# A change to a kernel

A Trainium2 kernel in raw Bass. Each change is traced through the code before it is run; then its result is given, and at the end why.

## The inputs

From the reference program:

~~~python
D_MODEL = 1024
BATCH = 1
SEQ = 512
DEPTH = 2
N_MIXERS = 2
PLE_DIM = 256
ATT_HEADS = 16
ATT_HEAD_DIM = 64
ATT_WIDTH = ATT_HEADS * ATT_HEAD_DIM
QUERY_BLOCK = 128
REC_HEADS = 8
REC_KEY_DIM = 128
REC_VAL_DIM = 128
REC_WIDTH = REC_HEADS * REC_KEY_DIM
REC_VWIDTH = REC_HEADS * REC_VAL_DIM
CHUNK = 64
N_ATT_LAYERS = (DEPTH + 1) // 2
N_REC_LAYERS = DEPTH // 2
EPS = 1e-6
DEPTH_2 = 1
GRID_W = 64
F32 = jnp.float32
HY_WIDTH = D_MODEL // 4
NA_HEAD_DIM = 64
NA_WIDTH = D_MODEL // 2
NA_HEADS = NA_WIDTH // NA_HEAD_DIM
POOL_WIDTH = D_MODEL // 4
POOL_WINDOWS = (2, 4, 8, 16)
POOL_GROUPS = len(POOL_WINDOWS)
POOL_GROUP_DIM = POOL_WIDTH // POOL_GROUPS
IN_WIDTH = 3 * HY_WIDTH + 3 * NA_WIDTH + POOL_WIDTH
SHORT_CONV = 3
FILTER_EMB = 33
FILTER_BANDS = (FILTER_EMB - 1) // 2
FILTER_HIDDEN = 64
DECAY_FAST = 0.3
DECAY_SLOW = 1.5
DECAY_TARGET = 1e-2
NA_KH_MAX = 8
NA_KW = 16
N_EXPERTS = 16
EC_CAPACITY = 2
EXPERT_FF = 2 * D_MODEL
_drawn_inputs = setup_inputs
def setup_inputs(seed=0):
    out = dict(first_inputs(seed))
    for name, value in second_inputs(seed + 1).items():
        if name != "x":
            out[name + "_2"] = value
    return out
def setup_inputs(seed=0):
    import zlib
    import numpy as np
    out = dict(_drawn_inputs(seed))
    spreads = {}
    factors = {'norm1_g_2': 3.758,
     'hy_short_b_2': 5.734,
     'hy_f_b1_2': 7.269,
     'hy_f_b2_2': 6.978,
     'hy_f_freq_2': 8.0,
     'na_rpb_2': 8.0,
     'mix_norm_g_2': 5.281,
     'norm2_g_2': 6.831,
     'final_g_2': 2.952}
    for name, (base, spread) in spreads.items():
        noise = np.random.default_rng([zlib.crc32(name.encode()), seed]).standard_normal(out[name].shape)
        drawn = base * np.exp(spread * noise) if base else spread * noise
        out[name] = __import__('jax').numpy.asarray(drawn.astype(out[name].dtype))
    for name, factor in factors.items():
        out[name] = (out[name] * factor).astype(out[name].dtype)
    return out
~~~

## The kernel

This version passes the check below. Parts that the changes do not touch are left out, as marked.

~~~python
from contextlib import ExitStack
import numpy as np
import concourse.bass as bass
from concourse import mybir
F32 = mybir.dt.float32
I32 = mybir.dt.int32
ALU = mybir.AluOpType
ACT = mybir.ActivationFunctionType
AX = mybir.AxisListType.X
P = 128
T = 512
TT = T // P
# ... lines 13 to 27 left out
NEG = -1.0e30
MAGIC = 12582912.0
TWO_PI_HI = 6.28125
TWO_PI_LO = 0.0019353071795864769
PI_IN = 3.1415925
def constants():
    ident = np.eye(P, dtype=np.float32)
    causal = np.zeros((P, T), np.float32)
    r = np.arange(P)
    causal[:, T - P:] = np.where(r[None, :] > r[:, None], NEG, 0.0)
    reset = np.ones((P, T), np.float32)
    reset[:, ::P] = 0.0
    col = 8 * (np.arange(P) // 64) + np.arange(P) % 8
    def window(first_query, first_key, keys):
        query, key = first_query + col[:, None], first_key + np.arange(keys)[None, :]
        start = np.clip(query - 8, 0, GW - 16)
        return np.where((key >= start) & (key < start + 16), 0.0, NEG).astype(np.float32)
    window = np.concatenate([window(16, 8, 32), window(0, 0, 24), window(48, 40, 24)], axis=1)
    slots = np.broadcast_to(np.arange(1, CAP + 1, dtype=np.float32), (P, CAP))
    slot = (np.arange(P) % CAP + 1).astype(np.float32)[:, None]
    table = np.concatenate([ident, causal, reset, window, slots, slot], axis=1)
    masks = np.zeros((P, LEVELS, 2, P // 2), np.int32)
    for level in range(LEVELS):
        half = 1 << level
        t = np.arange(P // 2)
        for odd in range(2):
            s = P - 1 - r if odd else r
            left = (s // half) % 2 == 0
            block = s // (2 * half)
            masks[:, level, odd, :] = left[:, None] & (block[:, None] == (t // half)[None, :])
    n = np.arange(T, dtype=np.float64)
    token = np.concatenate([256 * (i // 2) + 2 * np.arange(P) + i % 2 for i in range(TT)])
    half_freq = np.arange(T // 2) + 0.5
    angle = np.pi * np.outer(token, half_freq) / T
    dft = np.stack([np.cos(angle), np.sin(angle)])
    angle = np.pi * np.outer(half_freq, np.concatenate([np.arange(0, T, 2), np.arange(1, T, 2)])) / T
    inverse = np.stack([np.cos(angle), np.sin(angle)]) / T
    lin = np.linspace(0.0, 1.0, T)
    bands = np.linspace(1e-4, 15.0, 16)
    ang = 2.0 * np.pi * n / T
    z = np.concatenate([lin[None, :], np.cos(bands[:, None] * ang), -np.sin(bands[:, None] * ang)])
    deltas = np.abs(np.linspace(np.log(1e-2) / 0.3, np.log(1e-2) / 1.5, 256))
    decay = np.exp(-lin[:, None] * deltas[None, :])
    decay = np.concatenate([decay, decay], axis=1)[token]
    inv = np.zeros((256, T), np.float32)
    for g, w in enumerate((2, 4, 8, 16)):
        lo, hi = np.clip(n - w // 2, 0, T), np.clip(n + w // 2, 0, T)
        inv[64 * g:64 * g + 64] = (1.0 / (hi - lo)).astype(np.float32)
    f = lambda a: np.ascontiguousarray(a, dtype=np.float32)
    return {"table": f(table), "masks": masks.reshape(P, -1), "dft": f(dft), "inverse": f(inverse), "filter_z": f(z),
            "decay": f(decay), "inv_count": f(inv)}
class Ledger:
    def __init__(self, jobs, banks, by_act, by_dve):
        self.jobs, self.banks = jobs, banks
        self.drain_sem = {"act": by_act, "dve": by_dve}
        self.index = {name: j for j, (name, _) in enumerate(jobs)}
        assert len(self.index) == len(jobs)
        self.total = {"act": 0, "dve": 0}
        self.rank, self.reader = {}, {}
        for name, who in jobs:
            self.total[who] += 1
            self.rank[name], self.reader[name] = self.total[who], who
    def bank(self, name):
        return self.banks[self.index[name] % len(self.banks)]
    def nth(self, name):
        return self.index[name] + 1
    def drained(self, name):
        return self.drain_sem[self.reader[name]], self.rank[name]
    def reused(self, name):
        return self.index[name] >= len(self.banks)
    def freed(self, name):
        return self.drained(self.jobs[self.index[name] - len(self.banks)][0])
# ... lines 100 to 106 stand in the diff
    WEIGHT_SUMS += [("out", _layer, n) for n in (3, 2, 1, 4)] + [("gate", _layer, n) for n in (3, 2, 4, 1)]
    ROW_SUMS += [(_tag, _layer, n) for _tag in ("out", "gate") for n in (1, 3, 2, 4)]
    if _layer == 0:
        WEIGHT_SUMS += [("i1", 0, n) for n in (1, 2, 4, 3)]
        ROW_SUMS += [("i1", 0, n, t) for n in (1, 2, 4, 3) for t in range(2)]
FIRST_HEADS = [("f1", 0), ("f1", 1), ("q1", 0), ("q1", 1), ("f1", 2), ("g1", 0), ("g1", 1)]
def before_state(h):
    return [("q1", h + 2)] if h + 2 < RH else [("g1", 3 if h == RH - 2 else 5)]
def after_output(h):
    if h + 3 < RH:
        return [("f1", h + 3)]
    return {RH - 3: [("g1", 2)], RH - 2: [("g1", 4)], RH - 1: [("g1", 6), ("g1", 7)]}[h]
COLUMNS = [("hy", 4), ("pool", 0), ("hy", 0), ("hy", 2)] + [("qk", m) for m in range(NH // 2)]
EARLY = 4
SPECTRA = [(tag, j, part) for tag in ("H", "Z") for j in range(2) for part in range(2)]
def psum_jobs():
    def rows(name, first, second):
        yield (*name, 0), first
        yield (*name, 1), second
    def pre(n, i):
        yield from rows(("u", n, i), "dve", "dve")
    def row_part(tag, p):
        for t in range(2):
            yield (tag, p, t), ("act" if p in (1, 4) else "dve")
    def row_ending():
        yield ("i1", 1, 0), "act"
        yield from pre(1, 2)
        yield ("i1", 1, 1), "act"
        yield from row_part("i1", 2)
        yield from pre(1, 3)
        for p in (4, 6, 5, 3, 7):
            yield from row_part("i1", p)
    def row_joint(tag, layer, p):
        for t in range(2):
            yield (tag, layer, p, t), ("act" if p == 1 or (tag == "gate" and p == 4) else "dve")
    def tail(layer, middle=()):
        def turned(i):
            yield from rows(("h", layer, i), "act", "dve")
        def ple(i):
            yield from rows(("ple", layer, i), "dve", "dve")
        for p in (1, 2, 6, 5, 3, 7):
            yield from row_joint("out", layer, p)
        out, gate = list(row_joint("out", layer, 4)), list(row_joint("gate", layer, 2))
        yield from turned(0)
        yield out[0]
        yield from turned(1)
        yield out[1]
        yield from row_joint("gate", layer, 1)
        yield gate[0]
        yield from turned(2)
        yield gate[1]
        yield from turned(3)
        for p in (4, 6, 5):
            yield from row_joint("gate", layer, p)
        yield from middle
        yield from row_joint("gate", layer, 3)
        yield from ple(0)
        yield from ple(1)
        yield from row_joint("gate", layer, 7)
        for i in range(2):
            yield from pre(layer + 1, i)
            yield from ple(2 + i)
        if layer == 0:
            yield from row_ending()
            return
        yield ("cols", 0, "e"), "act"
        yield from pre(layer + 1, 2)
        yield ("cols", 1, "e"), "act"
        yield from pre(layer + 1, 3)
        yield ("cols", 2, "e"), "act"
        yield ("cols", 3, "e"), "act"
    yield from pre(0, 0)
# ... lines 179 to 187 left out
    for m in range(KT + 1):
        if m < KT and m % 2 == 0:
            yield from joint("q0", m // 2)
            yield from joint("k0", m // 2)
# ... lines 192 to 201 left out
        if m < KT:
            if ("g0", m // 2) not in JOINTS:
                yield ("g0s", m), "act"
            elif m % 2 == 0:
                yield from joint("g0", m // 2)
# ... lines 207 to 331 left out
def two_blocks(nc, a, out):
    ctx = ExitStack()
    with ctx:
# ... lines 335 to 338 left out
        arena = sb("arena", 49152)
# ... lines 340 to 352 left out
        q0, k0 = [cut(40960 + T * n, T) for n in range(2)], [cut(41984 + T * n, T) for n in range(2)]
        key_bias, masked_bias = [cut(43008 + T * n, T) for n in range(2)], [cut(44032 + T * n, T) for n in range(2)]
        g0 = [cut(45056 + 512 * n, T) for n in range(2)]
# ... lines 356 to 430 left out
        pscale = cols[:, 91:93]
        gain_rows = cols[:, 83:91]
        gain_u = [cols[:, 0:8], cols[:, 8:16], cols[:, 16:24], cols[:, 24:32]]
        gain_mix = cols[:, 32:40]
        hyw = [cols[:, 40 + 6 * n:46 + 6 * n] for n in range(4)]
        skip = cols[:, 64:66]
        lb0, lb1 = cols[:, 66:74], cols[:, 74:82]
        rgain = cols[:, 82:83]
        small = sb("small", 352)
        ss, rstd = small[:, 0:12], small[:, 12:24]
        mx = small[:, 24:32]
        mx_last = small[:, 200:208]
        nmx = small[:, 32:40]
        rs = small[:, 40:48]
        rinv = small[:, 48:52]
        lw = [small[:, 52 + 8 * n:60 + 8 * n] for n in range(5)]
        eb1 = small[:, 92:96]
        aff = small[:, 96:160]
        pos = small[:, 284:348]
        rmax, rsumr = small[:, 224:228], small[:, 228:232]
        top8 = small[0:NE, 232:240]
        mean, root = small[:, 240:252], small[:, 252:264]
        minus_half, inv_256, inv_512 = small[:, 264:265], small[:, 265:266], small[:, 266:267]
        affs = [small[:, 267:271], small[:, 348:352]]
        tile_ss, tile_mean, tile_rstd, tile_tmp = [small[:, c:c + 12] for c in (272, 160, 172, 184)]
        ranks = sb("ranks", 56)
        counts, place_of = ranks[:, 0:48].rearrange("p (e i n) -> p e i n", e=2, i=TT), ranks[:, 48:56]
        wfl = sb("wfl", KT * AH)
        w_small = wfl[:, :].rearrange("p (k n) -> p k n", k=KT)
        bf = sb("bf", 1)
        fpar = sb("fpar", 3)
        row = sb("row", D)
        poolw = sb("poolw", 2 * P)
        fw = sb("fw", 64 + 64)
        banks = [ctx.enter_context(nc.psum_tensor(f"bank{n}", [P, T], F32)) for n in range(8)]
        filled, by_act, by_dve = sem("filled"), sem("drained_act"), sem("drained_dve")
        led = Ledger(list(psum_jobs()), banks, by_act, by_dve)
        nth, drained = led.nth, led.drained
        dve_step, forget_logs = sem("dve_step"), sem("forget_logs")
        x_loaded, tab_loaded = [sem(f"x_loaded{i}") for i in range(TT)], sem("tab_loaded")
        const_loaded, forget_loaded = sem("const_loaded"), sem("forget_loaded")
        mean_set, root_set, half_set = sem("tile_mean_set"), sem("tile_root_set"), sem("minus_half_set")
        y_squared, h_squared = sem("y_squared"), sem("h_squared")
        h_mixed, h_done = sem("h_mixed"), sem("h_done")
        misc = sem("misc_loaded")
        scaled = sem("rows_scaled")
        slabs, slab_turn = {}, {}
        def slab(name, src, kt, n, at, after, follows=None):
            if follows is None:
                slabs[name] = (src, kt, n, at, after, sem("_".join(str(x) for x in ("loaded", *name))))
                slab_turn[name] = 1
            else:
                slabs[name] = (src, kt, n, at, after, slabs[follows][-1])
                slab_turn[name] = slab_turn[follows] + 1
        def slab_landed(name):
            return slabs[name][-1], 16 * slab_turn[name]
        def w_cols(w, c0, n):
            return w[:, c0:c0 + n].rearrange("(k p) n -> p k n", p=P)
        def half_slabs(tag, w, places, after, c0=0, follows=None):
            for s in range(2):
                slab((*tag, s), w_cols(w, c0 + 512 * s, 512), KT, 512, places[s], after[s],
                     None if follows is None else (*follows, s))
        wa, wr, wi = a["att_w_in"], a["rec_w_in"], a["w_in_2"]
        p_cols = lambda layer: a["ple_w_proj"][layer].rearrange("(k p) n -> p k n", p=P)
        half_slabs(("v0",), wa, (4096, 8192), (None, None), 2 * D)
        joint_loaded = {}
        for s in range(4):
            for n, (tag, c0) in enumerate((("q0", 0), ("k0", D), ("g0", 3 * D))):
                if s < 2:
                    joint_loaded[tag, s] = sem(f"joint_{tag}_{s}")
                for half in range(2):
                    slabs[(tag, s, half)] = (w_cols(wa, c0 + 512 * half + P * s, P), KT, P,
# ... lines 503 to 509 stand in the diff
            slab((tag, pair), w_cols(wr, c0, 256), KT, 256, at, after, (tag, pair - 2) if pair >= 2 and (tag, pair) != ("g1", 3) else None)
        half_slabs(("i1",), wr, (4096, 8192), (("out", 0, 4, 1), ("gate", 0, 5, 1)), 2 * D, ("v0",))
        rec_slab("f1", 0, 32768, TT)
        rec_slab("q1", 0, 34816, TT)
        rec_slab("f1", 1, 4096, ("i1", 7, 1))
        rec_slab("g1", 0, 6144, ("i1", 7, 1))
        rec_slab("q1", 1, 32768, ("f1", 1))
        rec_slab("f1", 2, 34816, ("q1", 1))
        rec_slab("q1", 2, 4096, ("f1", 3))
        rec_slab("f1", 3, 6144, ("g1", 1))
        rec_slab("q1", 3, 32768, ("q1", 3))
        rec_slab("g1", 1, 34816, ("f1", 5))
        rec_slab("g1", 2, 4096, ("q1", 5))
        rec_slab("g1", 3, 6144, ("f1", 7))
        half_slabs(("out", 1), a["rec_w_out"], (32768, 8192), (("g1", 3), ("o1", RH - 1)), 0, ("out", 0))
        half_slabs(("gate", 1), a["ple_w_gate"][1], (20480, 24576), (("o1", RH - 1),) * 2, 0, ("gate", 0))
        slab(("ple", 1), p_cols(1), 2, D, 36864, ("o1", RH - 1), ("ple", 0))
        rows_of = lambda x: x.rearrange("(k p) n -> p k n", p=P)
        slab(("decay",), rows_of(a["decay"]), TT, T, 32768, ("out", 1, 4, 1))
        for n in range(2):
            slab(("dft", n), rows_of(a["dft"][n]), TT, T // 2, 8192 + 1024 * n, ("out", 1, 4, 1))
        slab(("hy", 4), w_cols(wi, 512, 256), KT, 256, 16384, ("out", 1, 4, 1))
        slab(("pool", 0), w_cols(wi, 2304, 256), KT, 256, 18432, ("out", 1, 4, 1))
        slab(("hy", 0), w_cols(wi, 0, 256), KT, 256, 10240, ("out", 1, 4, 1))
        slab(("hy", 2), w_cols(wi, 256, 256), KT, 256, 40960, ("fh3", TT - 1))
        slab(("q2", 0), w_cols(wi, 768, 256), KT, 256, 24576, ("gate", 1, 7, 1))
        slab(("k2", 0), w_cols(wi, 1280, 256), KT, 256, 26624, ("gate", 1, 7, 1))
        slab(("v2", 0), w_cols(wi, 1792, 512), KT, 512, 20480, ("gate", 1, 7, 1))
        slab(("count",), rows_of(a["inv_count"]), 2, T, 45584, ("u", 2, 3, 1))
        slab(("bias",), None, NH, 256, 38912, ("cols", EARLY, "d"))
        slab(("q2", 1), w_cols(wi, 1024, 256), KT, 256, 20480, ("v2", 3))
        slab(("k2", 1), w_cols(wi, 1536, 256), KT, 256, 22528, ("v2", 3))
        slab(("out2", 0), w_cols(a["w_out_2"], 0, 512), KT, 512, 24576, ("cols", EARLY + 1, "d"))
        for n in range(2):
            slab(("inverse", n), rows_of(a["inverse"][n]), 2, T, 4096 + 1024 * n, ("cols", EARLY + 3, "d"))
        slab(("out2", 1), w_cols(a["w_out_2"], 512, 512), KT, 512, 20480, ("cols", EARLY + 3, "d"))
        weight_rank = {name: n + 1 for n, name in enumerate(WEIGHT_SUMS)}
        row_rank = {name: n + 1 for n, name in enumerate(ROW_SUMS)}
        def weights_summed(*name):
            return w_summed, weight_rank[name]
        def rows_added(*name):
            return rows_summed, row_rank[name]
        def row_weights(tag, layer):
            return [cut(slabs[(tag, layer, half)][3], KT, T) for half in range(2)]
        def quarter(x, k, late, t):
            return x[:, 4 * k:4 * k + 4, P * (2 * late + t):P * (2 * late + t) + P]
        def column_weights(engine, n):
            tag, m = COLUMNS[n]
            if tag != "qk":
                engine.wait_ge(*slab_landed((tag, m)))
                w = cut(slabs[(tag, m)][3], KT, 256)
                one, two = w[:, :, 0:P], w[:, :, P:2 * P]
            else:
                one, two = [cut(slabs[(x, m // 2)][3], KT, 256)[:, :, P * (m % 2):P * (m % 2) + P] for x in ("q2", "k2")]
                for x in ("q2", "k2"):
                    engine.wait_ge(*slab_landed((x, m // 2)))
            return one[:, 0:4], one[:, 4:8], two[:, 0:4], two[:, 4:8]
        def need_slab(pe, name):
            _, kt, n, at, _, _ = slabs[name]
            pe.wait_ge(*slab_landed(name))
            return cut(at, kt, n)
        def need_joint(engine, tag, j):
            engine.wait_ge(joint_loaded[tag, j % 2], 32 * (j // 2 + 1))
            return [cut(slabs[(tag, j, half)][3], KT, P) for half in range(2)]
        moe_filled, moe_act, moe_dve = sem("moe_filled"), sem("moe_drained_act"), sem("moe_drained_dve")
        moe = Ledger(list(moe_jobs()), banks[4:4 + MOE_BANKS], moe_act, moe_dve)
        ff_filled, sil_ready, h_ready2 = sem("gate_up_filled"), sem("silu_ready"), sem("hidden_ready")
        picks_ready = sem("picks_ready")
        w_read = sem("expert_slab_read")
        w_loaded = [sem(f"expert_slab{s}") for s in range(WRING)]
        scratch_written = sem("scratch_written")
        dma_row = sem("row_loaded")
# ... lines 582 to 592 left out
        rows_summed, w_summed, gates_ready = sem("token_halves_summed"), sem("weight_quarters_summed"), sem("joint_gates_ready")
# ... lines 594 to 716 left out
        def _(pool):
# ... lines 718 to 758 left out
            def weight_sums(tag, j):
                n = JOINTS.index((tag, j))
# ... lines 761 to 763 left out
                elif n >= 2:
                    pool.wait_ge(filled, nth((*JOINTS[n - 2], "d")))
# ... lines 766 to 778 left out
            weight_sums("q0", 0)
            weight_sums("k0", 0)
# ... lines 781 to 783 left out
            for m in range(KT):
                forget_rows(m)
                if m % 2 == 0 and ("g0", m // 2) in JOINTS:
                    weight_sums("g0", m // 2)
                if m % 2 == 1 and m < KT - 1:
                    weight_sums("q0", m // 2 + 1)
                    weight_sums("k0", m // 2 + 1)
# ... lines 791 to 913 left out
        def _(pe):
# ... lines 915 to 1075 left out
            def joint_projection(tag, j):
                n = JOINTS.index((tag, j))
# ... lines 1078 to 1098 left out
            def pair_gate(m):
                channel_major("g0s", m, need_joint(pe, "g0", m // 2)[m % 2], 0, UT0)
            def pair_scores0(m):
                for i in range(TT):
                    for n in range(2):
                        r = slice(AD * n, AD * n + AD)
                        bank = job_bank(("s0", 2 * m + n, i))
                        pe.matmul(bank[:, 0:P * (i + 1)], q0[m % 2][r, P * i:P * i + P], k0[m % 2][r, 0:P * (i + 1)],
# ... lines 1107 to 1125 left out
            for m in range(KT + 1):
                if m < KT and m % 2 == 0:
                    joint_projection("q0", m // 2)
                    joint_projection("k0", m // 2)
# ... lines 1130 to 1132 left out
                if m < KT:
# ... lines 1134 to 1136 left out
                    for tag in ("q0", "k0"):
# ... lines 1138 to 1141 left out
                if m < KT:
                    if ("g0", m // 2) not in JOINTS:
                        pair_gate(m)
                    elif m % 2 == 0:
                        joint_projection("g0", m // 2)
# ... lines 1147 to 1608 left out
        def _(act):
# ... lines 1610 to 1638 left out
            def joint_first(tag, j):
                n = JOINTS.index((tag, j))
                act.wait_ge(filled, nth((tag, j, "a")))
                act.activation(first_c[n % 2], led.bank((tag, j, "a"))[:, 0:256], ACT.Identity).then_inc(first_copied, 1)
            def joint_gate(j):
                act.wait_ge(*drained(("g0", j, "d")))
                for slot in range(2):
                    ins = act.activation(g0[slot], g0[slot], ACT.Silu)
                ins.then_inc(gates_ready, 1)
# ... lines 1648 to 1655 left out
            def tail(layer):
                rows = y[layer]
                def gates(i):
                    act.wait_ge(*drained(("gate", layer, 3, i) if i < 2 else ("gate", layer, 7, i - 2)))
                    act.activation(rows[:, i, :], rows[:, i, :], ACT.Sigmoid).then_inc(gates_ready, 1)
# ... lines 1661 to 1695 left out
            for m in range(KT + 1):
                if m >= 1:
                    for n in range(2):
                        softmax_exp(2 * m - 2 + n, [cut(prob0[n] + tri[i], P * (i + 1)) for i in range(TT)])
                    if ("g0", (m - 1) // 2) not in JOINTS:
                        copy(g0[(m - 1) % 2], ("g0s", m - 1), func=ACT.Silu)
                    elif m % 2 == 1:
                        joint_first("g0", m // 2)
                if m < KT and m % 2 == 0:
                    joint_first("q0", m // 2)
                    joint_first("k0", m // 2)
# ... lines 1707 to 1711 left out
                if m % 2 == 1 and ("g0", m // 2) in JOINTS:
# ... lines 1713 to 1930 left out
        def _(dve):
# ... lines 1932 to 1979 left out
            def joint_rows(tag, j, put):
                n = JOINTS.index((tag, j))
# ... lines 1982 to 2002 left out
            def put_gate(slot, c, part, more):
                return dve.tensor_tensor(g0[slot][:, c], part, more, ALU.add)
# ... lines 2005 to 2017 left out
                    for n in range(2):
                        name, o = ("s0", 2 * m + n, i), 4 * n + i
                        dve.wait_ge(filled, nth(name))
                        bank, dst = led.bank(name), cut(prob0[n] + tri[i], P * (i + 1))
                        if i >= 1:
                            dve.tensor_tensor_reduce(dst[:, 0:P * i], bank[:, 0:P * i], key_bias[n][:, 0:P * i], AD ** -0.5, NEG,
                                                     ALU.add, ALU.max, mx[:, o:o + 1])
                        dve.tensor_tensor_reduce(dst[:, own], bank[:, own], masked_bias[n][:, own], AD ** -0.5, NEG,
                                                 ALU.add, ALU.max, mx_last[:, o:o + 1]).then_inc(by_dve, 1)
                dve.wait_ge(*drained(("s0", 2 * m + 1, TT - 1)))
                for n in range(2):
                    o = 4 * n
                    step(dve.tensor_tensor(mx_last[:, o + 1:o + 4], mx_last[:, o + 1:o + 4], mx[:, o + 1:o + 4], ALU.max))
                    dve.tensor_scalar(nmx[:, o:o + 4], mx_last[:, o:o + 4], -1.0, None, ALU.mult).then_inc(scores_in, 1)
            def row_inverses(n, last):
                if last is not None:
                    dve.wait_ge(*drained(last))
                dve.wait_ge(probs_in, 4 * n + 4)
                step(dve.reciprocal(rinv[:, 0:4], rs[:, 4 * (n % 2):4 * (n % 2) + 4]))
            def i1_early_rows():
                for t in range(2):
                    dve.wait_ge(*drained(("i1", 1, t)))
                    dve.wait_ge(filled, nth(("i1", 2, t)))
                    dve.tensor_tensor(i1[:, t, 0:512], led.bank(("i1", 2, t))[:, :], i1_first[t], ALU.add).then_inc(by_dve, 1)
            def i1_rows():
                s1, s2, s3, s4 = i1_sums
                def reversed_quarter(k, late, t):
                    x = quarter(UT, k, late, t)
                    return x[:, :, ::-1] if t else x
                def token_sum(dst, t, one, two, op):
                    dve.tensor_tensor(dst[:, :, P * t:P * t + P], one, two, op).then_inc(rows_summed, 1)
                def part(x, t):
                    return x[:, :, P * t:P * t + P]
                dve.wait_ge(*drained(("u", 1, 3, 1)))
                for t in range(2):
                    token_sum(s1, t, reversed_quarter(0, 1, t), reversed_quarter(1, 1, t), ALU.add)
                for t in range(2):
                    dve.wait_ge(*rows_added("i1", 0, 1, t))
                    token_sum(s2, t, part(s1, t), reversed_quarter(0, 0, t), ALU.subtract)
                for t in range(2):
                    dve.wait_ge(*rows_added("i1", 0, 2, t))
                    token_sum(s4, t, reversed_quarter(1, 0, t), part(s2, t), ALU.subtract)
                for t in range(2):
                    token_sum(s3, t, reversed_quarter(0, 0, t), reversed_quarter(0, 1, t), ALU.subtract)
                def add(dst, p, t, more):
                    dve.wait_ge(filled, nth(("i1", p, t)))
                    return dve.tensor_tensor(dst, led.bank(("i1", p, t))[:, :], more, ALU.add)
                lo, hi = slice(0, 512), slice(512, 1024)
                first, second, fourth = i1_first, i1_second, i1_fourth
                for t in range(2):
                    add(second[t], 6, t, first[t]).then_inc(by_dve, 1)
                for t in range(2):
                    dve.wait_ge(*drained(("i1", 6, t)))
                    dve.wait_ge(*drained(("i1", 4, t)))
                    step(dve.tensor_tensor(i1[:, 2 + t, lo], i1[:, 2 + t, lo], second[t], ALU.add))
                for t in range(2):
                    add(fourth[t], 5, t, second[t]).then_inc(by_dve, 1)
                for t in range(2):
                    dve.wait_ge(*drained(("i1", 5, t)))
                    add(i1[:, t, hi], 3, t, fourth[t]).then_inc(by_dve, 1)
                for t in range(2):
                    add(i1[:, 2 + t, hi], 7, t, fourth[t])
                    add(i1[:, 2 + t, lo], 7, t, i1[:, 2 + t, lo]).then_inc(by_dve, 1)
            def row_weight(tag, layer, n):
                lo, hi = row_weights(tag, layer)
                t2, t4 = row_t2[layer], row_t4[layer]
                if n == 3:
                    dve.wait_ge(*slab_landed((tag, layer, 1)))
                    ins = dve.tensor_tensor(hi[:, 0:4, :], hi[:, 4:8, :], hi[:, 0:4, :], ALU.subtract)
                elif n == 2:
                    dve.wait_ge(*slab_landed((tag, layer, 0)))
                    dve.wait_ge(*weights_summed(tag, layer, 3))
# ... lines 2090 to 2096 stand in the diff
                elif n == 1:
                    dve.wait_ge(filled, nth((tag, layer, 1, 1)))
                    dve.wait_ge(*weights_summed(tag, layer, 2))
                    ins = dve.tensor_tensor(lo[:, 0:4, :], hi[:, 4:8, :], t2, ALU.subtract)
                else:
                    if tag == "out":
                        dve.wait_ge(filled, nth((tag, layer, 2, 1)))
                    dve.wait_ge(*weights_summed(tag, layer, 2))
                    ins = dve.tensor_tensor(t4 if tag == "gate" else lo[:, 4:8, :], lo[:, 4:8, :], t2, ALU.subtract)
                ins.then_inc(w_summed, 1)
            def input_weight(n):
                lo, hi = [cut(slabs[("i1", half)][3], KT, T) for half in range(2)]
                t1, t2, t4 = i1_weights
                if n == 1:
                    for half in range(2):
                        dve.wait_ge(*slab_landed(("i1", half)))
                    dve.wait_ge(filled, nth(("out", 0, 4, 1)))
                    ins = dve.tensor_tensor(t1, hi[:, 0:4, :], lo[:, 0:4, :], ALU.subtract)
                elif n == 2:
                    dve.wait_ge(*weights_summed("i1", 0, 1))
                    ins = dve.tensor_tensor(t2, hi[:, 4:8, :], t1, ALU.subtract)
                elif n == 4:
                    dve.wait_ge(filled, nth(("gate", 0, 7, 1)))
                    dve.wait_ge(*weights_summed("i1", 0, 2))
                    ins = dve.tensor_tensor(t4, lo[:, 4:8, :], t2, ALU.subtract)
                else:
                    ins = dve.tensor_tensor(hi[:, 0:4, :], hi[:, 4:8, :], hi[:, 0:4, :], ALU.subtract)
                ins.then_inc(w_summed, 1)
            def column_rows(i):
                dve.wait_ge(*drained(("u", 2, i, 1)))
                t1, t2, t3, t4 = [t.rearrange("p k (s r) -> p k s r", s=8)[:, :, :, 16 * (i - 2):16 * (i - 1)] for t in cols_t]
                rows = lambda k, i: UT[:, 4 * k:4 * k + 4, :].rearrange("p k (s r) -> p k s r", s=8)[:, :, :, 16 * i:16 * i + 16]
                b11, b12, b21, b22 = rows(0, i - 2), rows(0, i), rows(1, i - 2), rows(1, i)
                dve.tensor_tensor(t1, b12, b11, ALU.subtract).then_inc(cols_rows, 1)
                dve.tensor_tensor(t3, b22, b12, ALU.subtract).then_inc(cols_rows, 1)
                dve.wait_ge(cols_rows, 4 * (i - 2) + 1)
                dve.tensor_tensor(t2, b22, t1, ALU.subtract).then_inc(cols_rows, 1)
                dve.wait_ge(cols_rows, 4 * (i - 2) + 3)
                dve.tensor_tensor(t4, b21, t2, ALU.subtract).then_inc(cols_rows, 1)
            def column_joint(n):
                tag, m = COLUMNS[n]
                u2, u3, u4 = cols_u[n]
                first = cols_first[n]
                part = lambda name, c: led.bank(("cols", n, name))[:, c:c + 256]
                def put(slot, late, one, two):
                    if tag == "qk":
                        dst = (q2, k2)[slot][m % 2].rearrange("p (s t) -> p s t", s=8)[:, :, 32 * late:32 * late + 32]
                        one, two = [x.rearrange("p (s t) -> p s t", s=8) for x in (one, two)]
                    else:
                        row_ = hy[:, m + slot, 1:T + 1] if tag == "hy" else praw[:, m + slot, :]
                        dst = row_.rearrange("p (r s c) -> p s r c", r=8, s=8)[:, :, 4 * late:4 * late + 4, :]
                        one, two = [x.rearrange("p (s r c) -> p s r c", s=8, r=4) for x in (one, two)]
                    return dve.tensor_tensor(dst, one, two, ALU.add)
                dve.wait_ge(*drained(("cols", n, "e")))
                put(0, 0, first[:, 1, :], first[:, 0, :])
                dve.wait_ge(filled, nth(("cols", n, "b")))
                step(dve.tensor_tensor(u2, part("b", 0), first[:, 0, :], ALU.add))
                dve.tensor_tensor(u3, part("b", 256), u2, ALU.add).then_inc(by_dve, 1)
                dve.wait_ge(filled, nth(("cols", n, "c")))
                step(dve.tensor_tensor(u4, part("c", 0), u2, ALU.add))
                put(1, 1, part("c", 0), u3)
                put(0, 1, part("c", 256), u4).then_inc(by_dve, 1)
                dve.wait_ge(filled, nth(("cols", n, "d")))
                put(1, 0, part("d", 0), u3).then_inc(by_dve, 1)
            def tail(layer, xT, gain, mix_ready, middle=None, strips=False):
                rows_, lo, hi = y[layer], slice(0, 512), slice(512, D)
                def product(dst, name, more):
                    dve.wait_ge(filled, nth(name))
                    return dve.tensor_tensor(dst, led.bank(name)[:, :], more, ALU.add)
                def token_sums(tag, x, ns):
                    a11, a12, a21, a22 = x[:, 0:4, 0:256], x[:, 4:8, 0:256], x[:, 0:4, 256:512], x[:, 4:8, 256:512]
                    for n in ns:
                        if n == 1:
                            ins = dve.tensor_tensor(row_s1, a21, a22, ALU.add)
                        elif n == 3:
                            dve.wait_ge(*rows_added(tag, layer, 1))
                            ins = dve.tensor_tensor(a21, a11, a21, ALU.subtract)
                        elif n == 2:
                            dve.wait_ge(*rows_added(tag, layer, 3))
                            dve.wait_ge(filled, nth((tag, layer, 1, 1)))
                            ins = dve.tensor_tensor(a11, row_s1, a11, ALU.subtract)
                        else:
                            dve.wait_ge(*rows_added(tag, layer, 2))
                            dve.wait_ge(filled, nth((tag, layer, 2, 1)))
                            ins = dve.tensor_tensor(a12, a12, a11, ALU.subtract)
                        ins.then_inc(rows_summed, 1)
                def out_product(p, t):
                    early, late = rows_[:, t, :], rows_[:, 2 + t, :]
                    name = ("out", layer, p, t)
                    if p == 2:
                        dve.wait_ge(*drained(("out", layer, 1, t)))
                        product(early[:, lo], name, early[:, hi]).then_inc(by_dve, 1)
                    elif p == 6:
                        product(late[:, lo], name, early[:, hi]).then_inc(by_dve, 1)
                    elif p == 5:
                        dve.wait_ge(*drained(("out", layer, 6, t)))
                        product(late[:, hi], name, late[:, lo]).then_inc(by_dve, 1)
                    elif p == 3:
                        dve.wait_ge(*drained(("out", layer, 5, t)))
                        product(early[:, hi], name, late[:, hi]).then_inc(by_dve, 1)
                    elif p == 7:
                        dve.wait_ge(*drained(("out", layer, 3, t)))
                        product(late[:, hi], name, late[:, hi])
                        product(late[:, lo], name, late[:, lo]).then_inc(by_dve, 1)
                    else:
                        dve.wait_ge(*drained(("out", layer, 7, t)))
                        product(late[:, lo], name, late[:, lo]).then_inc(by_dve, 1)
                def gate_product(p, t):
                    early, late = rows_[:, t, :], rows_[:, 2 + t, :]
                    name = ("gate", layer, p, t)
                    if p == 2:
                        dve.wait_ge(*drained(("gate", layer, 1, t)))
                        product(early[:, lo], name, early[:, hi]).then_inc(by_dve, 1)
                    elif p == 6:
                        product(late[:, hi], name, early[:, hi]).then_inc(by_dve, 1)
                    elif p == 5:
                        product(late[:, hi], name, late[:, hi]).then_inc(by_dve, 1)
                    elif p == 3:
                        dve.wait_ge(*drained(("gate", layer, 5, t)))
                        product(early[:, hi], name, late[:, hi]).then_inc(by_dve, 1)
                    else:
                        dve.wait_ge(*drained(("gate", layer, 3, t)))
                        product(late[:, hi], name, late[:, hi])
                        product(late[:, lo], name, late[:, lo]).then_inc(by_dve, 1)
                def gate_partial(t):
                    late = rows_[:, 2 + t, :]
                    dve.wait_ge(*drained(("gate", layer, 6, t)))
                    dve.wait_ge(*drained(("gate", layer, 4, t)))
                    step(dve.tensor_tensor(late[:, lo], late[:, lo], late[:, hi], ALU.add))
                def post(i):
                    dve.wait_ge(y_squared, 4 * layer + i + 1)
                    r = tile_root(i, tile_ss[:, 2 * i:2 * i + 1], None)
                    dve.wait_ge(dma_row, 16 * (layer + 1))
                    step(dve.scalar_tensor_tensor(rows_[:, i, :], rows_[:, i, :], r, row[:, :], ALU.mult, ALU.mult))
                    dve.tensor_tensor(H[:, i, :], H[:, i, :], rows_[:, i, :], ALU.add).then_inc(h_mixed, 1)
                    dve.wait_ge(h_mixed, 4 * layer + i + 1)
                def ple(i):
                    g = rows_[:, i, :]
                    dve.wait_ge(gates_ready, 3 + 4 * layer + i + 1)
                    for half in range(2):
                        c = slice(512 * half, 512 * half + 512)
                        dve.wait_ge(filled, nth(("ple", layer, i, half)))
                        dve.tensor_tensor(g[:, c], led.bank(("ple", layer, i, half))[:, :], g[:, c], ALU.mult).then_inc(by_dve, 1)
                    dve.wait_ge(*drained(("ple", layer, i, 1)))
                    dve.tensor_tensor(H[:, i, :], H[:, i, :], g, ALU.add).then_inc(h_done, 1)
                    dve.wait_ge(h_done, 4 * layer + i + 1)
                def rows(i):
                    if i >= 2:
                        dve.wait_ge(filled, nth(("u", layer + 1, i - 2, 1)))
                    pre(layer + 1, i, u_rows[i % 2])
                def turned(i):
                    for half in range(2):
                        transposed(("u", layer + 1), i, half, xT, gain, strips)
                for ready in mix_ready:
                    dve.wait_ge(*ready)
                token_sums("out", mixT[layer], (1, 3))
                if layer == 1:
                    row_weight("out", 1, 3)
                    row_weight("out", 1, 2)
                token_sums("out", mixT[layer], (2,))
                out_product(2, 0)
                row_weight("out", layer, 1)
                out_product(2, 1)
                token_sums("out", mixT[layer], (4,))
                row_weight("out", layer, 4)
                out_product(6, 0)
                out_product(6, 1)
                row_weight("gate", layer, 3)
                out_product(5, 0)
                row_weight("gate", layer, 2)
                out_product(5, 1)
                row_weight("gate", layer, 4)
                out_product(3, 0)
                out_product(3, 1)
                for t in range(2):
                    post(t)
                    out_product(7, t)
                for t in range(2):
                    transposed(("h", layer), t, 1, hT2, None)
                    out_product(4, t)
                post(2)
                post(3)
                for t in range(2):
                    gate_product(2, t)
                    transposed(("h", layer), 2 + t, 1, hT2, None)
                dve.wait_ge(*drained(("h", layer, 3, 0)))
                dve.wait_ge(*drained(("h", layer, 3, 1)))
                token_sums("gate", hT2, (1, 3, 2, 4))
                row_weight("gate", layer, 1)
                for t in range(2):
                    gate_product(6, t)
                for t in range(2):
                    gate_partial(t)
                for t in range(2):
                    gate_product(5, t)
                if middle is not None:
                    middle()
                for t in range(2):
                    gate_product(3, t)
                ple(0)
                ple(1)
                rows(0)
                gate_product(7, 0)
                rows(1)
                gate_product(7, 1)
                if layer == 0:
                    input_weight(1)
                turned(0)
                ple(2)
                turned(1)
                ple(3)
                rows(2)
                rows(3)
# ... lines 2310 to 2364 left out
            for m in range(KT + 1):
# ... lines 2366 to 2374 left out
                if m % 2 == 1 and ("g0", m // 2) in JOINTS:
                    joint_rows("g0", m // 2, put_gate)
                if m < KT and m % 2 == 0:
                    joint_rows("q0", m // 2, put_heads(q0))
                    joint_rows("k0", m // 2, put_heads(k0))
# ... lines 2380 to 2386 left out
                if m >= 1:
                    if ("g0", (m - 1) // 2) not in JOINTS:
                        dve.wait_ge(*drained(("g0s", m - 1)))
                    else:
                        dve.wait_ge(gates_ready, (m - 1) // 2 + 1)
                    dve.wait_ge(filled, nth(("o0", m - 1)))
                    dve.tensor_tensor(mixT[0][:, PAIR[m - 1], :], led.bank(("o0", m - 1))[:, :], g0[(m - 1) % 2], ALU.mult
# ... lines 2394 to 2606 left out
            def unfolded(n, dst):
                tag, j, part = SPECTRA[n]
                even, odd, c = led.bank(SPECTRA[n])[:, 0:256], odd_sum[n % 2], slice(256 * part, 256 * part + 256)
                dve.wait_ge(first_copied, len(JOINTS) + n + 1)
# ... lines 2611 to 2922 left out
INPUTS = ["x", "p", "norm_post", "att_w_in", "att_b_f", "att_w_out", "rec_w_in", "rec_w_out",
          "ple_w_proj", "ple_w_gate", "w_in_2", "hy_f_w1_2", "hy_f_w2_2", "hy_f_wout_2", "na_rpb_2", "pool_w_2",
# ... lines 2925 to 2961 left out
~~~

## The check

Each version is built for the chip and then run in the instruction-level simulator with its race detector on. The run must end, and the outputs must be finite and agree with the reference within bounds. A version can fail by a data race, a semaphore race, a deadlock, NaN or inf, wrong values, a read of memory that it has not written, or a refusal by the build. The simulator fills memory that was never written with NaN and refuses most reads of bytes that still belong to an earlier tile.

## Change 1, to the kernel above

~~~diff
--- before.py
+++ after.py
@@ -100,7 +100,7 @@
 def turn(n):
     return "act" if n % 2 == 0 else "dve"
 PAIR = (0, 4, 1, 5, 2, 6, 3, 7)
-JOINTS = [("q0", 0), ("k0", 0), ("g0", 0), ("q0", 1), ("k0", 1), ("g0", 1), ("q0", 2), ("k0", 2), ("g0", 2), ("q0", 3), ("k0", 3)]
+JOINTS = [("q0", 0), ("k0", 0), ("g0", 0), ("q0", 1), ("k0", 1), ("g0", 1), ("q0", 2), ("k0", 2), ("g0", 2), ("q0", 3), ("k0", 3), ("g0", 3)]
 WEIGHT_SUMS = [(tag, j, n) for tag, j in JOINTS for n in range(1, 5)]
 ROW_SUMS = [("joint", 0, n) for n in range(1, 5)]
 for _layer in range(2):
@@ -503,7 +503,7 @@
                                              12288 + 6144 * (s % 2) + 2048 * n + 1024 * half,
                                              ("g0", s - 2, "d") if s >= 2 else None, joint_loaded[tag, s % 2])
         half_slabs(("out", 0), a["att_w_out"], (12288, 16384), (("g0", 2, "d"), ("q0", 3, "d")))
-        half_slabs(("gate", 0), a["ple_w_gate"][0], (36864, 20480), (("k0", 3, "d"), ("g0s", 7)))
+        half_slabs(("gate", 0), a["ple_w_gate"][0], (36864, 20480), (("g0", 3, "d"), ("g0", 3, "d")))
         slab(("ple", 0), p_cols(0), 2, D, 24576, ("o0", 7))
         def rec_slab(tag, pair, at, after):
             c0 = {"q1": 0, "f1": D, "g1": 3 * D}[tag] + 256 * pair
@@ -2090,7 +2090,7 @@
                     if tag == "gate":
                         dve.wait_ge(filled, nth(("out", layer, 6, 1)))
                     elif layer == 0:
-                        dve.wait_ge(*drained(("k0", 3, "d")))
+                        dve.wait_ge(*drained(("g0", 3, "d")))
                     else:
                         dve.wait_ge(filled, nth(("g1", RH - 1)))
                     ins = dve.tensor_tensor(t2, hi[:, 0:4, :], lo[:, 0:4, :], ALU.add)
~~~

### Trace

1. The hunks in order.
   - JOINTS gains ("g0", 3) as entry 11. This touches WEIGHT_SUMS, the PSUM jobs, `first_c`, `g0` slots, and the semaphores `w_summed`, `first_copied` and `gates_ready`.
   - The gate-0 slabs at 36864 and 20480 now both follow ("g0", 3, "d").
   - `row_weight` for "out", layer 0, n == 2 now waits for the drain of ("g0", 3, "d") before writing `t2`.

2. Does ("g0", 3) have sources? For s = 3, n = 2 its halves start at 12288 + 6144 + 4096 = 22528 and at 23552, so it ends at 24576. The loading rule `("g0", s - 2, "d")` covers all three tags, and `need_joint` waits for 32 * (3 // 2 + 1) = 64. Gate half 1 covers 20480 to 24576, which is k0 3 (20480 to 22528) and g0 3. Its new wait is on the last job of g0 3. Out half 0 (12288 to 16384) and half 1 (16384 to 20480) touch only the s = 2 slabs and q0 3. The places close.

3. Do the engines agree on the order of entry 11? At m = 6 the jobs yield q0 3, k0 3, then g0 3. Pool sums q0 3 and k0 3 at m = 5 and g0 3 at m = 6. PE projects q0, k0, g0 at m = 6. At m = 7 ACT takes `joint_first("g0", 3)` and DVE takes `joint_rows("g0", 3, put_gate)`. That is the shape g0 2 has at m = 4 and 5. Pool's wait on JOINTS[9], ("q0", 3, "d"), is for an earlier PE job. No cycle is visible.

4. Are the ranks right? `weight_rank` moves by four for every name after g0 3, and the pool makes four more sums. The calls of `row_weight("out", 0, 3)` and n == 2 are in left-out lines, so their place relative to `joint_rows("g0", 3, ...)` cannot be settled. `first_copied` in `unfolded` uses `len(JOINTS) + n + 1`, which follows the list.

5. Are the `g0` slots safe? `put_gate` at m = 7 refills slots 0 and 1. DVE read slot 1 for pair 5 at m = 6, before that. The product for pair 6 waits `gates_ready` for 6 // 2 + 1 = 4, and the one for pair 7 waits for 7 // 2 + 1 = 4. `joint_gate(3)` supplies the fourth increment, from the guarded block at odd m whose body is left out; its definition does one `then_inc(gates_ready, 1)` per call.

6. Who else counts on `gates_ready`? ACT's `gates(i)` in `tail` ends with `ACT.Sigmoid).then_inc(gates_ready, 1)`. DVE's `ple(i)` waits `gates_ready, 3 + 4 * layer + i + 1`. The 3 is the number of joint gates before: g0 0, 1, 2. The values were joint 1 to 3, layer-0 sigmoids 4 to 7, layer-1 sigmoids 8 to 11. They are now joint 1 to 4, layer-0 sigmoids 5 to 8, layer-1 sigmoids 9 to 12. The wait line is not in the diff.
   - Layer 0, i = 0: the wait is for 4, met already by `joint_gate(3)`; sigmoid 0 makes 5.
   - Layer 0, i = 2: the wait is for 6, met by sigmoid 1; sigmoid 2 makes 7.
   - Layer 1, i = 3: the wait is for 11, met by sigmoid 2; sigmoid 3 makes 12.

7. Does another wait order sigmoid 0 before `ple(0)`? DVE runs `gate_product(3, t)`, then `ple(0)`, whose other wait is `filled` for ("ple", 0, 0, half). That job's bank was last used eight jobs earlier: counting back over two gate 3, two gate 5, two gate 6 and two gate 4 jobs gives ("gate", 0, 4, 0). ACT drains it, but `gates(0)` starts only after `drained(("gate", layer, 3, 0))`, which is later. So bank reuse gives no edge. The ple product is projection times p and needs no sigmoid. The overview page of the Trainium skill says engines run in parallel and synchronise only through semaphores.

8. What memory is exposed? ACT reads and writes `rows[:, 0, :]` in place with Sigmoid. DVE reads and writes `g = rows_[:, 0, :]`, the same SBUF bytes, in the ple multiply. The Sigmoid is released by the gate 3 drain, and nothing printed orders the two.

9. Weighing: the slabs and job order hold. Left-out `row_weight` calls or leftover g0s names could cause another fault, but none is shown. The `gates_ready` threshold short by one is printed, and it leaves `ple(0)` unordered against its sigmoid on every schedule. The increments all come from ACT in one sequence, so this is better called a data race on `y` than a semaphore race. The race detector is expected to report it in the layer-0 tail.

Verdict before the run: it fails with a data race (chance of passing: 4 in 100).

### Result

The version failed with a data race.

~~~text
RaceCondition: Single-core race (core 0)
READ(arena) without proper synchronization with prior op WRITE(arena) which is Activation instruction #144, but this READ is only synchronized with Activation instructions through #143.
Prior Instruction I-7647 : ACT Activation wait:S[drained_dve]>=188 out=[dt.float32@arena_set+32768:[[49152, 128], [1, 1024]]] in=[dt.float32@arena_set+32768:[[49152, 128], [1, 1024]], 0, 1, 0] func=ActivationFunctionType.Sigmoid  update:S[joint_gates_ready]++1
Current Instruction I-9504 : DVE TensorTensor wait:S[filled]>=236 out=[dt.float32@arena_set+32768:[[49152, 128], [1, 512]]] in=[dt.float32@bank3_set:[[512, 128], [1, 512]], dt.float32@arena_set+32768:[[49152, 128], [1, 512]]] op=AluOpType.mult  update:S[drained_dve]++1
~~~

## Trying a fix

Steps 6 and 8 found this fault: I-7647 is the Sigmoid that updates `joint_gates_ready`, and I-9504 is the multiply in `ple(0)`, both at arena+32768. The base 3 in the `ple` wait must become 4, since entry ("g0", 3) adds one increment.

~~~diff
--- before.py
+++ after.py
@@ -2233,5 +2233,5 @@
                 def ple(i):
                     g = rows_[:, i, :]
-                    dve.wait_ge(gates_ready, 3 + 4 * layer + i + 1)
+                    dve.wait_ge(gates_ready, 4 + 4 * layer + i + 1)
                     for half in range(2):
                         c = slice(512 * half, 512 * half + 512)
~~~

The waits become 5 to 8 in layer 0 and 9 to 12 in layer 1, each equal to the count that its own sigmoid brings, so every `ple(i)` is ordered after it. No wait asks for more than the four joint gates and eight sigmoids supply, so no deadlock is expected. The remaining risk is a later fault in left-out lines that this race hid, such as another fixed count or a slab place; the printed slabs and slots look sound. Chance of passing: 86 in 100.

The patched version passed the check.

The patched version passed, which confirms that the base of the `ple(i)` wait was the whole fault for the simulator; it was not run on a chip. The patch cures the fault: each `ple(i)` now waits for the count that its own sigmoid brings. It adds no order beyond that and keeps all of the change. The printed code shows no other literal base on `gates_ready`; left-out lines could not be searched.

## Why change 1 failed

The rule that decides the case comes from the code: where increments come in one fixed sequence, as the ACT ones here do, and nothing else orders consumer after producer, a wait for a count must ask for at least the producer's position among all increments of that semaphore. Before the change, three joint gates put the layer-0 sigmoids at counts 4 to 7, and the literal 3 matched them, so the wait itself protected these lines.

A chip is exposed too. The Trainium skill's overview page says that engines synchronise only through semaphores, so DVE may multiply gates that the Sigmoid has not yet rewritten. Whether timing hides it there was not run.

The trace in hindsight. The forecast of the trace was right, and step 6 decided it: `ple(0)` waits for 4 while sigmoid 0 makes 5. The message's #143 and #144 number Activation instructions, not counts of `gates_ready`; they show that no wait covered the Sigmoid, and the shortfall of one in the count comes from the code. Steps 7 and 8 found the lack of another edge and the shared bytes, which the message confirms. Step 3 rested partly on left-out Pool and PE bodies, step 4 on the unseen `row_weight` calls, step 5 on the unseen caller of `joint_gate`, and step 7 on the left-out lines that hold other waits. The patched version differs from the failing one only in the wait's constant, so for the simulator it settles step 4's doubt about placement and step 9's doubt about leftover g0s names: neither fails the check.

To carry over. When a list gains an entry whose processing increments a shared semaphore, recount every later wait on that semaphore, above all those with a literal base such as the 3 in `ple(i)` rather than one derived from the list.
